# A change to a kernel

A Trainium2 kernel in raw Bass. Each change is traced through the code before it is run; then its result is given, and at the end why.

## The inputs

From the reference program:

~~~python
D_MODEL = 1024
BATCH = 1
SEQ = 256
DEPTH = 2
N_EVEN = (DEPTH + 1) // 2
N_ODD = DEPTH // 2
DN_ALPHA = (2.0 * DEPTH) ** 0.25
DN_BETA = (8.0 * DEPTH) ** -0.25
LN_EPS = 1e-5
NEG = -1e30
Q_BLOCK = 128
GM_WIDTH = D_MODEL // 2
GM_GROUPS = 4
GM_GROUP_DIM = GM_WIDTH // GM_GROUPS
GM_CHUNK = 128
MLA_HEADS = 8
MLA_NOPE = 64
MLA_ROPE = 32
MLA_V = 64
MLA_Q_RANK = D_MODEL // 4
MLA_KV_RANK = D_MODEL // 8
ROPE_BASE = 10000.0
AB_IN = 2 * GM_WIDTH + MLA_Q_RANK + MLA_KV_RANK + MLA_ROPE
AB_MIX = GM_WIDTH + MLA_HEADS * MLA_V
AB_SPLITS = (GM_WIDTH, 2 * GM_WIDTH, 2 * GM_WIDTH + MLA_Q_RANK,
             2 * GM_WIDTH + MLA_Q_RANK + MLA_KV_RANK)
NSA_HEADS = 16
NSA_GROUPS = 2
NSA_HPG = NSA_HEADS // NSA_GROUPS
NSA_DH = 64
NSA_CMP_LEN = 32
NSA_CMP_STRIDE = 16
NSA_CMP_HIDDEN = 256
NSA_SEL_LEN = 64
NSA_TOPK = 8
NSA_SEL_QBLOCK = 64
NSA_WINDOW = 512
NSA_BRANCHES = 3
NSA_KV = NSA_GROUPS * NSA_DH
C_MIX = NSA_HEADS * NSA_DH
NSA_FORCE = 1e4
MOE_GROUPS = 4
def setup_inputs(seed=0):
    out = dict(first_inputs(seed))
    for name, value in second_inputs(seed + 1).items():
        if name != "x":
            out[name + "_2"] = value
    return out
def setup_inputs(seed=0):
    import zlib
    import numpy as np
    out = dict(_drawn_inputs(seed))
    spreads = {}
    factors = {'ab_gm_ln_b': 7.038,
     'ab_mla_q_norm': 5.566,
     'ab_mla_kv_norm': 3.625,
     'c_cmp_pos': 3.972,
     'c_gate_b': 5.108,
     'moe_b_rg': 5.027,
     'moe_b_re': 5.488,
     'norm_mix_2': 7.652,
     'norm_ffn_2': 3.483,
     'attn_q_norm_2': 8.0,
     'attn_k_norm_2': 8.0,
     'moe_b_rg_2': 7.678,
     'moe_b_re_2': 6.547,
     'final_norm_2': 2.834}
    for name, (base, spread) in spreads.items():
        noise = np.random.default_rng([zlib.crc32(name.encode()), seed]).standard_normal(out[name].shape)
        drawn = base * np.exp(spread * noise) if base else spread * noise
        out[name] = __import__('jax').numpy.asarray(drawn.astype(out[name].dtype))
    for name, factor in factors.items():
        out[name] = (out[name] * factor).astype(out[name].dtype)
    return out
~~~

## The kernel

This version passes the check below. Parts that the changes do not touch are left out, as marked.

~~~python
from contextlib import ExitStack
import numpy as np
import concourse.bass as bass
from concourse import mybir
F32 = mybir.dt.float32
I32 = mybir.dt.int32
ALU = mybir.AluOpType
ACT = mybir.ActivationFunctionType
AX = mybir.AxisListType
P = 128
D = 1024
TOK = 256
TT = TOK // P
KC = D // P
# ... lines 15 to 17 left out
SLOT = 4096
# ... lines 19 to 22 left out
SIDE = P // CAP
# ... lines 24 to 32 left out
LN_EPS, RMS_EPS = 1e-5, 1e-6
CONSTS = 9
class Phase:
    def __init__(self, kind, layer, fn=0):
        self.kind, self.layer, self.fn = kind, layer, fn
        self.slot0 = 0
        self.moe = 0
        self.xt = 0
# ... lines 41 to 47 left out
def run_parts(fn, i):
    if fn == FN1:
        return [(i // 2, 2 * (i % 2), 0), (i // 2, 2 * (i % 2) + 1, 0)]
    half, w, pair = (i // 4, i // 2 % 2, i % 2) if i < 8 else ((i - 8) // 2, 2, i % 2)
# ... lines 52 to 54 left out
        self.slot, self.use, self.after = slot, use, after
def ring_places(plan):
    places = []
    last = {}
    uses = [0] * DEEP
    for ph in plan:
# ... lines 61 to 76 left out
def build_model(nc, a, out, plan):
    at = ring_places(plan)
    with ExitStack() as ctx:
        def sb(name, shape, dt=F32):
            return ctx.enter_context(nc.sbuf_tensor(name, shape, dt))
        def sem(name):
            return ctx.enter_context(nc.semaphore(name))
        ring = sb("ring", [P, RING, SLOT])
        X = sb("X", [P, TT, D])
        XT = sb("XT", [P, KC, TOK])
        HM = sb("HM", [P, TT, D])
        gain = sb("gain", [P, D])
        shift = sb("shift", [P, D])
# ... lines 90 to 96 stand in the diff
        work = sb("work", [P, 11248])
        wr = sb("wr", [P, KC, 4 + NE])
        br = sb("br", [4 + NE, 1])
        ident = sb("ident", [P, P])
        ones = sb("ones", [P, P])
        zeros = sb("zeros", [P, P])
        before = sb("before", [P, P])
# ... lines 104 to 107 left out
        stat = sb("stat", [P, 64])
# ... lines 109 to 111 left out
        acc = ctx.enter_context(nc.psum_tensor("acc", [P, TT, D], F32))
        pa = ctx.enter_context(nc.psum_tensor("pa", [P, 2, 512], F32))
        pb = ctx.enter_context(nc.psum_tensor("pb", [P, 2, 512], F32))
# ... lines 115 to 117 left out
        full = [sem(f"slot{i}_full") for i in range(DEEP)]
        freed = sem("slot_freed")
        h_ready = sem("h_ready")
        xt_ps = sem("xt_ps")
        xt_ready = sem("xt_ready")
# ... lines 123 to 129 left out
        var_ready = sem("var_ready")
# ... lines 131 to 136 left out
        S = {}
# ... lines 138 to 148 left out
        def slot(q):
            i = at[q].slot
            return ring[:, i, :] if i < RING else lent[i - RING]
        def slot_wait(eng, q):
            eng.wait_ge(full[at[q].slot], FILL * at[q].use)
# ... lines 154 to 160 left out
        def bc(v, shape):
            return v.to_broadcast(shape)
# ... lines 163 to 182 left out
        def input_wait(eng, ph, t=TT - 1):
# ... lines 184 to 188 left out
        def transpose_tensor(pe, src, ph=None):
# ... lines 190 to 199 left out
        def transpose_vector(dve, n, dst):
            dve.wait_ge(xt_ps, 2 * n + 2)
            nc.vector.tensor_copy(dst[:, :, P:TOK], by_chunk(pb)).then_inc(xt_ready, 1)
# ... lines 203 to 217 left out
        def pow_pool(pool, cols, eps=None):
            n = served.next()
            pool.wait_ge(var_ready, n)
            x = stat[:, cols]
            if eps is not None:
                nc.gpsimd.tensor_scalar(x, x, eps, None, ALU.add).then_inc(eps_added, 1)
                pool.wait_ge(eps_added, n)
            else:
                pool.sem_inc(eps_added, 1)
            nc.gpsimd.tensor_tensor(x, x, half[:, 0:cols.stop - cols.start], ALU.pow).then_inc(rstd_ready, 1)
        def tile_pows(pool, eps, between=None):
# ... lines 229 to 232 left out
        def rstd_wait(dve):
            dve.wait_ge(rstd_ready, awaited.next())
        def ln_vector(dve, ph, link, mixed=False):
# ... lines 236 to 254 left out
        def mod_of(i):
            return mod[:, i * D:(i + 1) * D]
        def square_scalar(act, x, col, to=junk, ready=var_ready):
# ... lines 258 to 260 left out
        def squares_scalar(act, first, to=junk):
# ... lines 262 to 372 left out
        def router_vector(dve, ph, link):
# ... lines 374 to 397 left out
            v.tensor_tensor(dif, l2, l1, ALU.subtract).then_inc(rexp_in, 1)
# ... lines 399 to 417 left out
            dve.sem_inc(extra_ready, 1)
        def whole_sync(sp, ph, g):
            names = moe_names(ph)
            for i in range(moe_slots(ph.fn)):
                q = ph.slot0 + g * moe_slots(ph.fn) + i
                if at[q].after is None and at[q].slot >= RING:
                    lent_wait(sp, ph, at[q].slot)
                w, j, half = run_parts(ph.fn, i)[0]
                src = names[w][g * SIDE + j:g * SIDE + j + 2].rearrange("j (h p r) f -> h p j (r f)", h=ph.fn // FN1, p=P)[half]
                slot_free(sp, q)
                sp.dma_start(slot(q).rearrange("p (j f) -> p j f", j=2), src).then_inc(full[at[q].slot], FILL)
        def lent_wait(sp, ph, i):
            mixer = plan[ph.i - 1]
            if i == DEEP - 1 and ph.fn == FN2:
# ... lines 432 to 440 stand in the diff
            n = moe_slots(ph.fn)
            n_down = ph.fn // P
            rows = SLOT // (2 * SIDE * ph.fn)
            for i in range(n):
                dst = slot_of(i)
                wait_free(i)
                if i < n - n_down:
                    for m, w in enumerate((gate, up)):
                        h = ph.fn // FN1
                        per = moe_slots(ph.fn) - n_down
                        src = w[ex].rearrange("j (h p c r) f -> h c p j (r f)", h=h, p=P, r=rows)[i * h // per, i % (per // h)]
                        sp.dma_start(dst[:, m * SLOT // 2:(m + 1) * SLOT // 2].rearrange("p (j f) -> p j f", j=SIDE), src).then_inc(fills(i), inc)
                else:
                    for m in range(2):
                        c = i - (n - n_down)
                        src = down[bass.ds(g * SIDE + m * 2, 2)].rearrange("j (h p c) f -> h c p j f", p=P, c=2)[c // 2, c % 2]
                        sp.dma_start(dst[:, m * SLOT // 2:(m + 1) * SLOT // 2].rearrange("p (j f) -> p j f", j=2), src).then_inc(fills(i), inc)
# ... lines 458 to 496 left out
        def round_tensor(pe, ph, r, t, wait_full, free, slot_of, whole=False):
# ... lines 498 to 624 left out
        def moe_other(eng, ph, body, last=False):
# ... lines 626 to 670 left out
        MODC = 6 * D // 512
# ... lines 672 to 676 left out
        c_mod = work[:, 9200:9200 + 2 * D]
        d_bank = acc[:, 0, 512:D]
        cond_ready, cond_silu = sem("cond_ready"), sem("cond_silu")
        part_copied, row_ps, row_copied, sel_ready = sem("part_copied"), sem("row_ps"), sem("row_copied"), sem("selectors_ready")
        work_free = sem("work_free")
        bias_loaded = sem("bias_loaded")
        rows_moved = [sem(f"rows_moved{i}") for i in range(2)]
        def rows_count(layer, n):
            done = 0
            for l in range(layer + 1):
                for m in range(n % 2, MODC if l < layer else n + 1, 2):
# ... lines 688 to 693 stand in the diff
            for n in range(MODC):
                q = ph.slot_mod + n
                dst = slot(q).rearrange("p (k c) -> p k c", k=KC)
                src = w[:, n * 512:(n + 1) * 512].rearrange("(k p) c -> p k c", p=P)
                slot_fill(sp, q, [(dst[:, 0:4, :], src[:, 0:4, :]), (dst[:, 4:8, :], src[:, 4:8, :])])
        def cond_vector(dve, layer):
            nc.vector.memset(d_cond, 0.0).then_inc(cond_ready, 1)
        def cond_scalar(act, ph, layer):
            act.wait_ge(cond_ready, layer + 1)
            nc.scalar.activation(d_cond[:, :, 0:2], raw[:, :].rearrange("p (c k) -> p k c", c=2), ACT.Silu).then_inc(cond_silu, 1)
        def between(block, ph, layer, early):
            def step(eng, i):
                n = early + i // 2
                if i % 2 and n < MODC:
                    block(eng, ph, layer, n, early)
            return step
        def block_tensor(pe, ph, layer, n, early):
            if n == 0:
                pe.wait_ge(cond_silu, layer + 1)
            else:
                pe.wait_ge(part_copied, MODC * layer + n)
            q = ph.slot_mod + n
            slot_wait(pe, q)
            w = slot(q).rearrange("p (k c) -> p k c", k=KC)
            for r in range(2):
                for j in range(SIDE):
                    k = SIDE * r + j
                    last = nc.tensor.matmul(d_bank[j * CAP:(j + 1) * CAP, :], d_cond[:, k, :], w[:, k, :], start=(r == 0), stop=(r == 1))
            last.then_inc(freed, 1)
        def block_scalar(act, ph, layer, n, early):
            act.wait_ge(freed, ph.slot_mod + n + 1)
            if n >= 2:
                act.wait_ge(rows_moved[n % 2], rows_count(layer, n - 2))
            nc.scalar.copy(d_part(n, early), d_bank).then_inc(part_copied, 1)
        def rows_pool(pool, layer, early):
            if layer:
                pool.wait_ge(row_ps, MODC + CTXC)
            pool.dma_start(mod_rows[64:64 + MODC, :], a["b_mod_2"][layer].rearrange("(n c) -> n c", c=512)).then_inc(bias_loaded, 16)
            for n in range(MODC):
                pool.wait_ge(part_copied, MODC * layer + n + 1)
                part = d_part(n, early)
                pool.dma_start(mod_rows[4 * n:4 * n + 4, :], part[0:P:CAP, :]).then_inc(rows_moved[n % 2], 16)
                if layer == 0 and n < CTXC:
                    pool.dma_start(mod_rows[48 + 4 * n:52 + 4 * n, :], part[1:P:CAP, :]).then_inc(rows_moved[n % 2], 16)
# ... lines 738 to 756 left out
        def mod_scalar(act, ph):
            act.wait_ge(work_free, ph.layer + 1)
            for lo, hi in ((0, N_SHIFT_SCALE), (N_SHIFT_SCALE, MODC + CTXC)):
                nc.scalar.copy(d_sel[:, lo:hi, :], bc(select[:, lo:hi].unsqueeze(2), [P, hi - lo, P])).then_inc(sel_ready, 1)
            if ph.layer == 0:
# ... lines 762 to 765 left out
                for t in range(TT):
                    nc.scalar.mul(g_cx[:, t, :], ctx_in[:, t, :], stat[:, 34 + t:35 + t]).then_inc(cx_normed, 1)
            for i, n in enumerate(mod_blocks(ph)):
# ... lines 769 to 771 left out
                dst = mod[:, n * 512:(n + 1) * 512] if n < MODC else c_mod[:, (n - MODC) * 512:(n - MODC + 1) * 512]
                nc.scalar.copy(dst, mod_bank(i)).then_inc(row_copied, 1)
# ... lines 774 to 777 left out
        def stream_sync(sp, w, q0, n, kk, width):
            for i in range(n):
                dst = slot(q0 + i)[:, 0:kk * width].rearrange("p (k c) -> p k c", k=kk)
                src = weights_of(w, slice(0, width), kk, i)
# ... lines 782 to 785 left out
        t_e = area.take(2, 2 * 512)
        t_m = area.take(2, 4)
        t_s = area.take(2, 4)
        s_done, s_masked, s_max, s_exp = sem("scores_done"), sem("scores_masked"), sem("scores_max"), sem("scores_exp")
        s_sumr, s_norm, s_pt, s_ptc, s_pv = sem("sum_inverse"), sem("weights_ready"), sem("weights_ps"), sem("weights_copied"), sem("values_done")
# ... lines 791 to 798 stand in the diff
            n0, n = ph.att0, ph.natt
            for i in range(n + 3):
                if i < n:
                    if i >= 2:
                        pe.wait_ge(s_exp, n0 + i - 1)
                    for dst, lhs, rhs in sp["scores"](i, s_banks(i)):
                        last = nc.tensor.matmul(dst, lhs, rhs, start=True, stop=True)
                    last.then_inc(s_done, 1)
                j = i - 2
                if 0 <= j < n:
                    pe.wait_ge(s_norm, n0 + j + 1)
                    if j >= 1:
                        pe.wait_ge(s_ptc, n0 + j)
                    for dst, src in sp["blocks"]:
                        last = nc.tensor.transpose(acc[:, 1, dst:dst + P], sp["e"][:, j % 2, src:src + P], ident[:, :])
                    last.then_inc(s_pt, 1)
                j = i - 3
# ... lines 816 to 823 stand in the diff
                if sp["extra"]:
                    sp["extra"](pe, i)
        def att_scalar(act, ph, sp):
            n0, n = ph.att0, ph.natt
            w = len(sp["blocks"]) * P
            for i in range(n + 3):
                if i < n:
                    act.wait_ge(s_max, n0 + i + 1)
                    if i >= 2:
                        act.wait_ge(s_pt, n0 + i - 1)
                    flat = s_banks(i)[:, :, :].rearrange("p a c -> p (a c)")
                    for lo, k, width in sp["rows"]:
                        for u in range(2):
                            c = slice(u * 512 + lo, u * 512 + lo + width)
                            last = nc.scalar.activation(sp["e"][:, i % 2, c], flat[:, c], ACT.Exp, bias=t_m[:, i % 2, k + u:k + u + 1],
                                                        accum_out=t_s[:, i % 2, k + u:k + u + 1])
                    last.then_inc(s_exp, 1)
                j = i - 2
                if 0 <= j < n:
                    act.wait_ge(s_pt, n0 + j + 1)
                    if j >= 2:
                        act.wait_ge(s_pv, n0 + j - 1)
                    nc.scalar.copy(sp["pt"][:, j % 2, 0:w], acc[:, 1, 0:w]).then_inc(s_ptc, 1)
# ... lines 847 to 853 stand in the diff
            n0, n = ph.att0, ph.natt
            v = nc.vector
            for i in range(n + 1):
# ... lines 857 to 871 left out
                if j >= 0:
                    dve.wait_ge(s_exp, n0 + j + 1)
                    sums = t_s[:, j % 2, 0:2 * len(sp["rows"])]
                    v.reciprocal(sums, sums).then_inc(s_sumr, 1)
                    dve.wait_ge(s_sumr, n0 + j + 1)
                    if sp["gate"]:
                        sums = sums.rearrange("p (t u) -> p t u", u=2)
                        v.tensor_tensor(sums, sums, sp["gate"](j), ALU.mult).then_inc(s_gated, 1)
                        dve.wait_ge(s_gated, j + 1)
                    for lo, k, width in sp["rows"]:
# ... lines 882 to 887 stand in the diff
                for c in range(KC):
                    if t == 0 and c % 4 == 0:
                        slot_wait(pe, q0 + c // 4)
                    w = slot(q0 + c // 4).rearrange("p (k c) -> p k c", k=4)[:, c % 4, :]
                    for h in range(2):
                        last = nc.tensor.matmul(acc[:, t, h * 512:(h + 1) * 512], XT[:, c, t * P:(t + 1) * P], w[:, h * 512:(h + 1) * 512],
                                                start=(c == 0), stop=(c == KC - 1))
                    if c == 3 and t == 1:
                        last.then_inc(freed, 1)
                if t == 0:
                    last.then_inc(mix_done, 1)
            last.then_inc(freed, 1)
            pe.wait_ge(freed, q0 + 2)
            pe.sem_inc(mix_done, 1)
        NH, HD, NKV = 16, 64, 4
# ... lines 903 to 905 left out
        g_k = work[:, 0:2048].rearrange("p (t j u e) -> p t j u e", t=4, j=NKV, u=2)
        g_hct = area.take(KC, TOK)
        g_q = g_hct
        g_v = area.take(4, NKV * HD)
        g_tmp = area.take(D)
        area.at = 8480
        g_root = area.take(48)
        g_turn = area.take(TT, 2, 2, 2, HD // 2)
        g_rope = rope[:, :].rearrange("p (t s a e) -> p t s a e", t=TT, s=2, a=2)
# ... lines 915 to 1020 stand in the diff
                    for u in range(2):
# ... lines 1022 to 1080 stand in the diff
        f_copied = [sem(f"dft_copied{i}") for i in range(2)]
        def fourier_sync(sp, ph):
            stream_sync(sp, a["fourier_w_o_2"][0], ph.slot0, 2, 4, D)
        def ahead_pool(pool, ph):
            if plan[ph.i + 1].layer == 0:
                pool.wait_ge(phase_done, ph.i)
# ... lines 1087 to 1093 stand in the diff
            cx = stat[:, 34:34 + TT]
            nc.gpsimd.tensor_scalar(cx, cx, RMS_EPS, None, ALU.add).then_inc(cx_rstd, 1)
            pool.wait_ge(cx_rstd, 1)
            nc.gpsimd.tensor_tensor(cx, cx, half[:, 0:TT], ALU.pow).then_inc(cx_rstd, 1)
# ... lines 1098 to 1100 left out
        def fourier_tensor(pe, ph):
            input_wait(pe, ph)
            pe.wait_ge(f_loaded, 16)
# ... lines 1104 to 1120 left out
        def fourier_scalar(act, ph):
            for c in range(1, KC, 2):
# ... lines 1123 to 1125 left out
                nc.scalar.mul(f_a[:, c, TOK:], ps[:, TOK:], -1.0).then_inc(f_copied[1], 1)
            act.wait_ge(f_done, 1)
            nc.scalar.copy(XT[:, 0:4, :], acc[:, 0, :].rearrange("p (k c) -> p k c", c=TOK)).then_inc(s_out, 1)
# ... lines 1129 to 1142 left out
        NM, NOPE, ROPE, MV = 8, 64, 32, 64
        HQ = NOPE + ROPE
        GW = D // 2
        NGM = GW // P
# ... lines 1147 to 1193 left out
        def ab_spec():
            def scores(i, banks):
                for t in range(TT):
                    for u in range(2):
                        w = (t + 1) * P
                        yield banks[:, u, t * P:t * P + w], b_qt[:, 2 * i + u, t * P:(t + 1) * P], b_kt[:, 2 * i + u, 0:w]
            def values(i, weights):
                for t in range(TT):
                    for u in range(2):
# ... lines 1203 to 1209 stand in the diff
            stream_sync(sp, a["ab_w_o"][0], ph.slot0 + 4, 2, 4, D)
        def ab_pool(pool, ph):
            pool.wait_ge(consts, CONSTS)
            nc.gpsimd.memset(b_qt[HQ:P, :, :], 0.0).then_inc(pad_cleared, 1)
# ... lines 1214 to 1222 left out
        def ab_tensor(pe, ph):
            transpose_tensor(pe, X, ph)
            pe.wait_ge(xt_ready, 2 * (ph.xt + 1))
            for k in range(KC):
                q = ph.slot0 + k // 2
                if k % 2 == 0:
                    slot_wait(pe, q)
                w = slot(q)[:, 0:2 * AB_IN].rearrange("p (k c) -> p k c", k=2)[:, k % 2, :]
                fl = dict(start=(k == 0), stop=(k == KC - 1), skip_group_check=True)
# ... lines 1232 to 1234 left out
                for t in range(TT):
                    lat = XT[:, k, t * P:(t + 1) * P]
                    nc.tensor.matmul(acc[:, t, 0:GW], lat, w[:, GW:2 * GW], **fl)
                    last = nc.tensor.matmul(acc[:, t, 512:512 + LAT], lat, w[:, 2 * GW:AB_IN], **fl)
                if k % 2:
                    last.then_inc(freed, 1)
# ... lines 1241 to 1367 left out
            def rotate(dst1, dst2, x1, x2, cos, sin, u1, u2):
                link(v.tensor_tensor(u1, x1, sin, ALU.mult))
                link(v.tensor_tensor(u2, x2, sin, ALU.mult))
                link(v.tensor_tensor(dst1, x1, cos, ALU.mult))
                link(v.tensor_tensor(dst2, x2, cos, ALU.mult))
                link(v.tensor_tensor(dst1, dst1, u2, ALU.subtract))
                link(v.tensor_tensor(dst2, dst2, u1, ALU.add))
# ... lines 1375 to 1401 left out
        SH, SG, SD = 16, 2, 64
        CL, CS = 32, 16
        NB = TOK // CS - CL // CS + 1
# ... lines 1405 to 1407 left out
        CC = CL * SD // P
# ... lines 1409 to 1438 left out
        def nsa_spec(extra=None):
            def scores(i, banks):
                pair, br = i // 2, i % 2
# ... lines 1442 to 1446 left out
            def values(i, weights):
                pair, br = i // 2, i % 2
                g = 2 * pair // (SH // SG)
                dst = [acc[u * SD:(u + 1) * SD, 0, 0:TOK] for u in range(2)]
                if br == 0:
                    for u in range(2):
                        yield dst[u], n_vc[:, g, :], n_pct[:, 2 * pair + u, :], True, False
                for t in range(TT):
                    for u in range(2):
# ... lines 1456 to 1462 stand in the diff
            stream_sync(sp, a["c_w_in"][0], ph.slot0, 4, 2, C_IN)
            for i, w in enumerate((a["c_w_ck1"][0], a["c_w_cv1"][0])):
                stream_sync(sp, w, ph.slot0 + 4 + i, 1, CC, HID)
            w_mod_sync(sp, ph, 0)
            stream_sync(sp, a["c_w_o"][0], ph.slot_mod + MODC, 2, 4, D)
        def nsa_pool(pool, ph):
            pool.wait_ge(phase_done, ph.i)
            for dst, src in ((n_w2[:, 0, :, :], a["c_w_ck2"][0].rearrange("(c p) n -> p c n", p=P)),
# ... lines 1471 to 1477 stand in the diff
                pool.dma_start(dst, src).then_inc(small, 16)
            nc.gpsimd.memset(n_open, 1.0).then_inc(n_opened, 1)
            nc.gpsimd.memset(n_shut, 0.0).then_inc(n_opened, 1)
            pool.wait_ge(n_opened, 2)
# ... lines 1482 to 1491 left out
        def nsa_tensor(pe, ph):
            transpose_tensor(pe, X, ph)
            pe.wait_ge(xt_ready, 2 * (ph.xt + 1))
            def w_of(k):
                return slot(ph.slot0 + k // 2)[:, 0:2 * C_IN].rearrange("p (k c) -> p k c", k=2)[:, k % 2, :]
            for k in range(KC):
                if k % 2 == 0:
                    slot_wait(pe, ph.slot0 + k // 2)
# ... lines 1500 to 1708 left out
        def _(dve):
# ... lines 1710 to 1713 left out
            for ph in plan:
                if ph.kind == "moe":
# ... lines 1716 to 1718 left out
                    if ph.i + 1 < len(plan) and plan[ph.i + 1].kind == "mod":
                        dve.sem_inc(work_free, 1)
# ... lines 1721 to 1727 left out
                dve.sem_inc(phase_done, 1)
                if ph.i + 1 < len(plan) and ph.fn == FN1 and plan[ph.i + 1].kind == "mod":
                    dve.sem_inc(x_ready, TT)
            if final:
                dve.wait_ge(ln_loaded, 32 * (last_ph.ln + 2))
                for t in range(TT):
                    rstd_wait(dve)
                    nc.vector.scalar_tensor_tensor(X[:, t, :], X[:, t, :], stat[:, 32 + t:33 + t], gain[:, :], ALU.mult, ALU.mult).then_inc(result_ready, 1)
def make_plan(kinds):
    plan = []
    slot = 0
    moe = xt = h = ln = small = att = out_ = masked = rows = mix = x = 0
    for i, (kind, layer, fn) in enumerate(kinds):
        ph = Phase(kind, layer, fn)
        ph.i = i
# ... lines 1743 to 1745 left out
        ph.narrow = sum(q.fn == FN1 for q in plan)
        ph.slot0, ph.moe, ph.xt, ph.h, ph.ln, ph.att0, ph.out0, ph.masked0 = slot, moe, xt, h, ln, att, out_, masked
        ph.natt = {"ab": 4, "nsa": 16, "gqa": 16}.get(kind, 0)
# ... lines 1749 to 1755 stand in the diff
        moe += kind == "moe"
        xt += {"mod": 0, "fourier": 0, "gqa": 2}.get(kind, 1)
        att += ph.natt
        out_ += ph.nout
        masked += ph.natt if kind in ("ab", "nsa") else 0
        ln += kind not in ("mod", "gqa")
        ph.lnh = h
        h += block1
        ph.mix = mix
# ... lines 1765 to 1767 left out
        ph.x0 = x
# ... lines 1769 to 1816 left out
~~~

## The check

Each version is built for the chip and then run in the instruction-level simulator with its race detector on. The run must end, and the outputs must be finite and agree with the reference within bounds. A version can fail by a data race, a semaphore race, a deadlock, NaN or inf, wrong values, a read of memory that it has not written, or a refusal by the build. The simulator fills memory that was never written with NaN and refuses most reads of bytes that still belong to an earlier tile.

## Change 1, to the kernel above

~~~diff
--- before.py
+++ after.py
@@ -90,7 +90,7 @@
         mod = sb("mod", [P, 6 * D])
         mod_rows = sb("mod_rows", [P, 512])
         select = sb("select", [P, 16])
-        early = sb("early", [P, D])
+        early_rows = sb("early", [P, D])
         raw = sb("raw", [P, 2 * KC])
         rope = sb("rope", [P, TT * 64])
         hgain = sb("hgain", [P, 2, 64])
@@ -432,9 +432,9 @@
                 sp.wait_ge(h_ready, TT * ph.h)
             else:
                 sp.wait_ge(s_out, mixer.out0 + mixer.nout)
-                if mixer.kind in ("nsa", "gqa"):
+                if mixer.kind == "nsa":
                     for n in (MODC - 2, MODC - 1):
-                        sp.wait_ge(rows_moved[n % 2], rows_count(mixer.kind == "gqa", n))
+                        sp.wait_ge(rows_moved[n % 2], rows_count(0, n))
         def round_sync(sp, ph, g, wait_free, fills, slot_of, inc):
             gate, up, down = moe_names(ph)
             ex = bass.ds(g * SIDE, SIDE)
@@ -688,6 +688,8 @@
                     done += 32 if l == 0 and m < CTXC else 16
             return done
         def d_part(n, early):
+            if early is None:
+                return early_rows[:, n % 2 * 512:(n % 2 + 1) * 512]
             return work[:, 5120 + n % 2 * 512:5632 + n % 2 * 512] if n >= early else XT[:, 2 * (n % 2):2 * (n % 2) + 2, :].rearrange("p k c -> p (k c)")
         def w_mod_sync(sp, ph, layer):
             w = a["w_mod_2"][layer]
@@ -791,8 +793,8 @@
         s_gated, s_out = sem("gated_inverse"), sem("heads_copied")
         def s_banks(i):
             return (pa, pb)[i % 2]
-        CAUSAL = dict(e=t_e, rows=[(0, 0, P), (P, 2, TOK)], blocks=[(0, 0), (P, P), (2 * P, 512), (3 * P, 512 + P), (512, TOK), (512 + P, 512 + TOK)])
-        WHOLE = dict(e=HM, rows=[(0, 0, 512)], blocks=[(b * P, b * P) for b in range(8)])
+        CAUSAL = dict(e=t_e, places=1, extra_vector=None, rows=[(0, 0, P), (P, 2, TOK)], blocks=[(0, 0), (P, P), (2 * P, 512), (3 * P, 512 + P), (512, TOK), (512 + P, 512 + TOK)])
+        WHOLE = dict(e=t_e, places=2, rows=[(0, 0, 512)], blocks=[(b * P, b * P) for b in range(8)])
         def pair_rows(v, lo, w):
             return v.rearrange("p (u c) -> p u c", u=2)[:, :, lo:lo + w]
         def att_tensor(pe, ph, sp):
@@ -816,8 +818,8 @@
                 if j >= 0:
                     pe.wait_ge(s_ptc, n0 + j + 1)
                     done = j // sp["per_pair"]
-                    if j % sp["per_pair"] == 0 and done:
-                        pe.wait_ge(s_out, ph.out0 + ph.nout - n // sp["per_pair"] + done)
+                    if j % sp["per_pair"] == 0 and done >= sp["places"]:
+                        pe.wait_ge(s_out, ph.out0 + ph.nout - n // sp["per_pair"] + done - sp["places"] + 1)
                     for dst, lhs, rhs, first, end in sp["values"](j, sp["pt"][:, j % 2, :]):
                         last = nc.tensor.matmul(dst, lhs, rhs, start=first, stop=end, skip_group_check=True)
                     last.then_inc(s_pv, 1)
@@ -847,7 +849,8 @@
                 j = i - 3
                 if j >= 0 and j % sp["per_pair"] == sp["per_pair"] - 1:
                     act.wait_ge(s_pv, n0 + j + 1)
-                    nc.scalar.copy(sp["out"][:, j // sp["per_pair"], :], acc[:, 0, 0:TOK]).then_inc(s_out, 1)
+                    to, heads = sp["out"](j // sp["per_pair"])
+                    nc.scalar.copy(to, heads).then_inc(s_out, 1)
                 if sp["extra"]:
                     sp["extra"](act, i)
         def att_vector(dve, ph, sp):
@@ -882,6 +885,8 @@
                         x = pair_rows(sp["e"][:, j % 2, :], lo, width)
                         last = v.tensor_tensor(x, x, bc(t_s[:, j % 2, k:k + 2].unsqueeze(2), [P, 2, width]), ALU.mult)
                     last.then_inc(s_norm, 1)
+                if sp["extra_vector"]:
+                    sp["extra_vector"](dve, i)
         def out_tensor(pe, ph, q0):
             pe.wait_ge(s_out, ph.out0 + ph.nout)
             for t in range(TT):
@@ -915,106 +920,142 @@
         g_kt = work[:, 9200:11248].rearrange("p (j t) -> p j t", j=NKV)
         cx_loaded, cx_var, cx_rstd, cx_normed = sem("context_loaded"), sem("context_squares"), sem("context_rstd"), sem("context_normed")
         cx_ready, q_copied = sem("context_ready"), sem("q_copied")
-        g_sq = [g_tmp, XT[:, 4:8, :].rearrange("p k c -> p (k c)")]
-        q_squared = sem("queries_squared")
-        qk_var, qk_root = sem("qk_squares"), sem("qk_roots")
-        qk_ready, qkt_ps, qkt_copied = sem("qk_ready"), sem("qkt_ps"), sem("qkt_copied")
-        G_EARLY = 3
-        def gqa_spec(extra=None):
+        g_sq = [shift[:, :], t_e[:, 0, :]]
+        kv_done, q_done, q_squared = sem("keys_values_done"), sem("queries_done"), sem("queries_squared")
+        k_ready, kt_ps, kt_copied = sem("keys_ready"), sem("keys_t_ps"), sem("keys_t_copied")
+        q_ready, qt_ps, qt_copied = sem("queries_ready"), sem("queries_t_ps"), sem("queries_t_copied")
+        PAIRS = NH // 2
+        def gqa_spec(extra=None, extra_vector=None):
             def scores(i, banks):
-                pair, t = i // TT, i % TT
+                t, pair = i // PAIRS, i % PAIRS
                 for u in range(2):
                     r = slice(u * HD, (u + 1) * HD)
                     yield banks[:, u, :], g_q[r, pair, t * P:(t + 1) * P], g_kt[r, 2 * pair // (NH // NKV), :]
             def values(i, weights):
-                pair, t = i // TT, i % TT
-                j = 2 * pair // (NH // NKV)
+                j = 2 * (i % PAIRS) // (NH // NKV)
                 for b in range(4):
                     for u in range(2):
-                        yield (acc[u * HD:(u + 1) * HD, 0, t * P:(t + 1) * P], g_v[:, b, j * HD:(j + 1) * HD],
+                        yield (acc[u * HD:(u + 1) * HD, 0, i % 2 * P:(i % 2 + 1) * P], g_v[:, b, j * HD:(j + 1) * HD],
                                weights[:, (4 * u + b) * P:(4 * u + b + 1) * P], b == 0, b == 3)
-            return dict(WHOLE, scores=scores, values=values, masked=False, gate=None, per_pair=TT, extra=extra, out=XT,
-                        pt=work[:, 0:2048].rearrange("p (a c) -> p a c", a=2))
+            def out(n):
+                t, pair = n // PAIRS, n % PAIRS
+                return XT[:, pair, t * P:(t + 1) * P], acc[:, 0, n % 2 * P:(n % 2 + 1) * P]
+            return dict(WHOLE, scores=scores, values=values, masked=False, gate=None, per_pair=1, extra=extra, extra_vector=extra_vector,
+                        out=out, pt=work[:, 0:2048].rearrange("p (a c) -> p a c", a=2))
+        BLOCK_AT = {i: n for n, i in enumerate([1, 2, 3, 4, *range(7, MODC + 3)])}
+        TURN_AT = {5: 0, 6: 1}
+        def second_heads(h):
+            return acc[:, 0, 512:D].rearrange("p (k c) -> p k c", c=P), g_q[:, 4 * h:4 * h + 4, P:TOK]
         def gqa_sync(sp, ph):
             stream_sync(sp, a["attn_w_qkv_2"][0], ph.slot0, 4, 2, D + 2 * NKV * HD)
             w_mod_sync(sp, ph, 1)
             stream_sync(sp, a["attn_w_o_2"][0], ph.slot_mod + MODC, 2, 4, D)
         def gqa_pool(pool, ph):
             tile_pows(pool, RMS_EPS)
-            rows_pool(pool, 1, G_EARLY)
+            pow_pool(pool, slice(32, 48))
+            for t in range(TT):
+                pow_pool(pool, slice(16 * t, 16 * t + 16))
+            rows_pool(pool, 1, None)
             next_router_pool(pool, ph)
         def gqa_tensor(pe, ph):
+            def w_of(k):
+                return slot(ph.slot0 + k // 2)[:, 0:3072].rearrange("p (k c) -> p k c", k=2)[:, k % 2, :]
             transpose_tensor(pe, HM, ph)
+            pe.wait_ge(xt_ready, 2 * (ph.xt + 1))
+            for k in range(KC):
+                if k % 2 == 0:
+                    slot_wait(pe, ph.slot0 + k // 2)
+                for t in range(TT):
+                    last = nc.tensor.matmul(acc[:, 0, t * 512:(t + 1) * 512], XT[:, k, t * P:(t + 1) * P], w_of(k)[:, D:D + 512],
+                                            start=(k == 0), stop=(k == KC - 1))
+            last.then_inc(kv_done, 1)
             pe.wait_ge(cx_ready, 1)
-            pe.wait_ge(xt_ready, 2 * (ph.xt + 1))
             transpose_tensor(pe, g_cx)
             pe.wait_ge(xt_ready, 2 * (ph.xt + 2))
             for k in range(KC):
-                q = ph.slot0 + k // 2
-                if k % 2 == 0:
-                    slot_wait(pe, q)
-                w = slot(q)[:, 0:3072].rearrange("p (k c) -> p k c", k=2)[:, k % 2, :]
                 for t in range(TT):
-                    fl = dict(start=(k == 0), stop=(k == KC - 1))
-                    lat = XT[:, k, t * P:(t + 1) * P]
-                    for h in range(2):
-                        nc.tensor.matmul(acc[:, t, h * 512:(h + 1) * 512], lat, w[:, h * 512:(h + 1) * 512], **fl)
-                    nc.tensor.matmul(pa[:, t, :], lat, w[:, D:D + 512], **fl)
-                    last = nc.tensor.matmul(pb[:, t, :], g_hct[:, k, t * P:(t + 1) * P], w[:, D:D + 512], **fl)
-                if k % 2:
-                    last.then_inc(freed, 1)
-            pe.wait_ge(q_copied, TT)
-            for n in range(G_EARLY):
-                block_tensor(pe, ph, 1, n, G_EARLY)
-            pe.wait_ge(part_copied, MODC + G_EARLY)
-            for t in range(TT):
-                pe.wait_ge(qk_ready, t + 1)
-                for c in range(KC):
-                    last = nc.tensor.transpose(acc[:, c // 4, (c % 4) * TOK + t * P:(c % 4) * TOK + (t + 1) * P],
-                                               HM[:, t, c * P:(c + 1) * P], ident[:, :])
-            pe.wait_ge(qk_ready, TT + 1)
+                    last = nc.tensor.matmul(pa[:, t, :], g_hct[:, k, t * P:(t + 1) * P], w_of(k)[:, D:D + 512],
+                                            start=(k == 0), stop=(k == KC - 1))
+            last.then_inc(kv_done, 1)
+            for k in range(KC):
+                for h in range(2):
+                    last = nc.tensor.matmul(acc[:, 1, h * 512:(h + 1) * 512], XT[:, k, 0:P], w_of(k)[:, h * 512:(h + 1) * 512],
+                                            start=(k == 0), stop=(k == KC - 1))
+            last.then_inc(q_done, 1)
+            pe.wait_ge(k_ready, 1)
             for j in range(NKV):
                 for t in range(4):
                     last = nc.tensor.transpose((pa, pb)[j // 2][:, j % 2, t * P:(t + 1) * P],
                                                work[:, (t * NKV + j) * P:(t * NKV + j + 1) * P], ident[:, :])
-            last.then_inc(qkt_ps, 1)
-            pe.wait_ge(qkt_copied, 2)
-            att_tensor(pe, ph, gqa_spec(between(block_tensor, ph, 1, G_EARLY)))
+            last.then_inc(kt_ps, 1)
+            for k in range(KC):
+                for h in range(2):
+                    last = nc.tensor.matmul(acc[:, 0, h * 512:(h + 1) * 512], XT[:, k, P:TOK], w_of(k)[:, h * 512:(h + 1) * 512],
+                                            start=(k == 0), stop=(k == KC - 1))
+                if k % 2:
+                    last.then_inc(freed, 1)
+            pe.wait_ge(q_ready, 1)
+            for c in range(KC):
+                last = nc.tensor.transpose(acc[:, 1, c * P:(c + 1) * P], HM[:, 0, c * P:(c + 1) * P], ident[:, :])
+            last.then_inc(qt_ps, 1)
+            pe.wait_ge(kt_copied, 2)
+            pe.wait_ge(qt_copied, 2)
+            pe.wait_ge(q_copied, TT)
+            def extra(pe, i):
+                if i in BLOCK_AT:
+                    if i == 7:
+                        pe.wait_ge(qt_copied, 4)
+                    block_tensor(pe, ph, 1, BLOCK_AT[i], None)
+                if i in TURN_AT:
+                    h = TURN_AT[i]
+                    if h == 0:
+                        pe.wait_ge(part_copied, MODC + 4)
+                        pe.wait_ge(q_ready, 2)
+                    else:
+                        pe.wait_ge(qt_copied, 3)
+                    for c in range(4):
+                        last = nc.tensor.transpose(second_heads(h)[0][:, c, :], HM[:, 1, (4 * h + c) * P:(4 * h + c + 1) * P], ident[:, :])
+                    last.then_inc(qt_ps, 1)
+            att_tensor(pe, ph, gqa_spec(extra))
             out_tensor(pe, ph, ph.slot_mod + MODC)
         def gqa_scalar(act, ph):
             transpose_scalar(act, ph.xt, XT)
             transpose_scalar(act, ph.xt + 1, g_hct)
             cond_scalar(act, ph, 1)
+            act.wait_ge(q_done, 1)
+            nc.scalar.activation(g_sq[0], acc[:, 1, :], ACT.Square).then_inc(q_squared, 1)
+            nc.scalar.copy(HM[:, 0, :], acc[:, 1, :]).then_inc(q_copied, 1)
+            act.wait_ge(kt_ps, 1)
+            nc.scalar.copy(g_kt[:, 0:2, :], pa[:, :, :]).then_inc(kt_copied, 1)
+            nc.scalar.copy(g_kt[:, 2:4, :], pb[:, :, :]).then_inc(kt_copied, 1)
             act.wait_ge(freed, ph.slot0 + 4)
-            for t in range(TT):
-                nc.scalar.activation(g_sq[t], acc[:, t, :], ACT.Square).then_inc(q_squared, 1)
-                nc.scalar.copy(HM[:, t, :], acc[:, t, :]).then_inc(q_copied, 1)
-            for n in range(G_EARLY):
-                block_scalar(act, ph, 1, n, G_EARLY)
-                if n == 0:
-                    act.wait_ge(qk_var, 1)
-                    nc.scalar.activation(g_root, stat[:, 0:48], ACT.Sqrt).then_inc(qk_root, 1)
-            for n in (G_EARLY - 2, G_EARLY - 1):
-                act.wait_ge(rows_moved[n % 2], rows_count(1, n))
-            act.wait_ge(qkt_ps, 1)
-            nc.scalar.mul(g_q[:, 0:4, :], acc[:, 0, :].rearrange("p (k c) -> p k c", c=TOK), HD ** -0.5)
-            nc.scalar.copy(g_kt[:, 0:2, :], pa[:, :, :]).then_inc(qkt_copied, 1)
-            att_scalar(act, ph, gqa_spec(between(block_scalar, ph, 1, G_EARLY)))
+            nc.scalar.activation(g_sq[1], acc[:, 0, :], ACT.Square).then_inc(q_squared, 1)
+            nc.scalar.copy(HM[:, 1, :], acc[:, 0, :]).then_inc(q_copied, 1)
+            act.wait_ge(qt_ps, 1)
+            nc.scalar.mul(g_q[:, 0:4, 0:P], acc[:, 1, 0:512].rearrange("p (k c) -> p k c", c=P), HD ** -0.5).then_inc(qt_copied, 1)
+            def extra(act, i):
+                if i in BLOCK_AT:
+                    block_scalar(act, ph, 1, BLOCK_AT[i], None)
+                if i in TURN_AT:
+                    turned, to = second_heads(TURN_AT[i])
+                    act.wait_ge(qt_ps, 2 + TURN_AT[i])
+                    nc.scalar.mul(to, turned, HD ** -0.5).then_inc(qt_copied, 1)
+            att_scalar(act, ph, gqa_spec(extra))
         def gqa_vector(dve, ph, link):
             v = nc.vector
             cond_vector(dve, 1)
             dve.wait_ge(small, ph.small)
             dve.wait_ge(row_copied, ph.rows0 - MODC + N_SHIFT_SCALE)
-            link(v.scalar_tensor_tensor(shift[:, :], mod_of(1), 1.0, early[:, :], ALU.add, ALU.mult))
-            link(v.scalar_tensor_tensor(c_mod[:, D:], c_mod[:, D:], 1.0, early[:, :], ALU.add, ALU.mult))
+            link(v.scalar_tensor_tensor(shift[:, :], mod_of(1), 1.0, early_rows[:, :], ALU.add, ALU.mult))
+            link(v.scalar_tensor_tensor(c_mod[:, D:], c_mod[:, D:], 1.0, early_rows[:, :], ALU.add, ALU.mult))
             for t in range(TT):
                 modulate_vector(dve, link, 0, t, TT * (ph.h - 1) + t + 1)
+            transpose_vector(dve, ph.xt, XT)
             dve.wait_ge(cx_normed, TT)
             for t in range(TT):
                 link(v.tensor_tensor(g_cx[:, t, :], g_cx[:, t, :], c_mod[:, D:], ALU.mult))
                 link(v.tensor_tensor(g_cx[:, t, :], g_cx[:, t, :], c_mod[:, 0:D], ALU.add))
             dve.sem_inc(cx_ready, 1)
-            transpose_vector(dve, ph.xt, XT)
             transpose_vector(dve, ph.xt + 1, g_hct)
             for w in range(2):
                 for c in range(2):
@@ -1022,59 +1063,70 @@
                         g = hgain[:, w, :].rearrange("p (a u e) -> p a u e", a=2, u=2)[:, :, u, :]
                         link(v.tensor_tensor(g_turn[:, :, w, c, u, :].rearrange("p t (a e) -> p t a e", a=2), g_rope[:, :, c, :, :],
                                              bc(g.unsqueeze(1), [P, TT, 2, 16]), ALU.mult))
-            dve.wait_ge(freed, ph.slot0 + 4)
-            for i, bank in enumerate((pa, pb)):
+            for i, bank in enumerate((acc[:, 0, :].rearrange("p (t c) -> p t c", t=TT), pa)):
+                dve.wait_ge(kv_done, i + 1)
+                link(v.tensor_copy(g_k[:, 2 * i:2 * i + 2, :, 0, :], bank[:, :, 0:256].rearrange("p t (j e) -> p t j e", j=NKV)))
                 link(v.tensor_copy(g_v[:, 2 * i:2 * i + 2, :], bank[:, :, 256:512]))
-                link(v.tensor_copy(g_k[:, 2 * i:2 * i + 2, :, 0, :], bank[:, :, 0:256].rearrange("p t (j e) -> p t j e", j=NKV)))
             keys = work[:, 0:2048].rearrange("p (n u e) -> p n u e", u=2, e=HD)[:, :, 0, :]
-            for t in range(TT):
-                dve.wait_ge(q_squared, t + 1)
-                link(v.tensor_reduce(stat[:, 16 * t:16 * t + 16], g_sq[t].rearrange("p (h e) -> p h e", e=HD), AX.X, ALU.add))
-            sq = g_sq[0].rearrange("p (h e) -> p h e", e=HD)
+            sq = g_tmp.rearrange("p (h e) -> p h e", e=HD)
             link(v.tensor_tensor(sq, keys, keys, ALU.mult))
             link(v.tensor_reduce(stat[:, 32:48], sq, AX.X, ALU.add))
-            link(v.tensor_scalar(stat[:, 0:48], stat[:, 0:48], 1.0 / HD, RMS_EPS, ALU.mult, ALU.add))
-            dve.sem_inc(qk_var, 1)
-            dve.wait_ge(qk_root, 1)
-            rs, x = g_root, stat[:, 0:48]
-            link(v.reciprocal(rs, rs))
-            link(v.tensor_tensor(x, x, rs, ALU.mult))
-            link(v.tensor_tensor(x, x, rs, ALU.mult))
-            link(v.tensor_scalar(x, x, -0.5, 1.5, ALU.mult, ALU.add))
-            link(v.tensor_tensor(x, x, rs, ALU.mult))
+            v.tensor_scalar(stat[:, 32:48], stat[:, 32:48], 1.0 / HD, RMS_EPS, ALU.mult, ALU.add).then_inc(var_ready, 1)
             def rotate(x, t, w):
                 n = x.shape[1]
                 x5 = x.rearrange("p h (a u e) -> p h a u e", a=2, u=2)
                 x1, x2 = x5[:, :, :, 0, :], x5[:, :, :, 1, :]
                 turn = [[bc(g_turn[:, t, w, c, u, :].rearrange("p (a e) -> p a e", a=2).unsqueeze(1), [P, n, 2, 16]) for u in range(2)] for c in range(2)]
                 u1, u2 = (g_tmp[:, o:o + 32 * n].rearrange("p (h a e) -> p h a e", h=n, a=2) for o in (0, 512))
-                link(v.tensor_tensor(u1, x1, turn[1][0], ALU.mult))
-                link(v.tensor_tensor(u2, x2, turn[1][1], ALU.mult))
-                link(v.tensor_tensor(x1, x1, turn[0][0], ALU.mult))
-                link(v.tensor_tensor(x2, x2, turn[0][1], ALU.mult))
-                link(v.tensor_tensor(x1, x1, u2, ALU.subtract))
-                link(v.tensor_tensor(x2, x2, u1, ALU.add))
-            for t in range(TT):
-                dve.wait_ge(q_copied, t + 1)
-                x = HM[:, t, :].rearrange("p (h e) -> p h e", e=HD)
-                link(v.tensor_tensor(x, x, bc(stat[:, 16 * t:16 * t + 16].unsqueeze(2), [P, 16, HD]), ALU.mult))
-                rotate(x, t, 0)
-                dve.sem_inc(qk_ready, 1)
+                return [lambda: v.tensor_tensor(u1, x1, turn[1][0], ALU.mult),
+                        lambda: v.tensor_tensor(u2, x2, turn[1][1], ALU.mult),
+                        lambda: v.tensor_tensor(x1, x1, turn[0][0], ALU.mult),
+                        lambda: v.tensor_tensor(x2, x2, turn[0][1], ALU.mult),
+                        lambda: v.tensor_tensor(x1, x1, u2, ALU.subtract),
+                        lambda: v.tensor_tensor(x2, x2, u1, ALU.add)]
+            rstd_wait(dve)
             link(v.tensor_tensor(keys, keys, bc(stat[:, 32:48].unsqueeze(2), [P, 16, HD]), ALU.mult))
             for t in range(TT):
-                rotate(keys[:, t * NKV:(t + 1) * NKV, :], t, 1)
+                for step in rotate(keys[:, t * NKV:(t + 1) * NKV, :], t, 1):
+                    link(step())
             own = keys[:, TT * NKV:, :]
             link(v.tensor_tensor(own, own, bc(hgain[:, 1, :].unsqueeze(1), [P, TT * NKV, HD]), ALU.mult))
-            link(v.tensor_copy(work[:, 0:2048].rearrange("p (n u e) -> p n u e", u=2, e=HD)[:, :, 1, :], keys))
-            dve.sem_inc(qk_ready, 1)
-            dve.wait_ge(qkt_ps, 1)
-            v.tensor_scalar(g_q[:, 4:8, :], acc[:, 1, :].rearrange("p (k c) -> p k c", c=TOK), HD ** -0.5, None, ALU.mult)
-            v.tensor_copy(g_kt[:, 2:4, :], pb[:, :, :]).then_inc(qkt_copied, 1)
-            att_vector(dve, ph, gqa_spec())
+            v.tensor_copy(work[:, 0:2048].rearrange("p (n u e) -> p n u e", u=2, e=HD)[:, :, 1, :], keys).then_inc(k_ready, 1)
+            def spread(t):
+                dve.wait_ge(q_squared, t + 1)
+                cols = stat[:, 16 * t:16 * t + 16]
+                link(v.tensor_reduce(cols, g_sq[t].rearrange("p (h e) -> p h e", e=HD), AX.X, ALU.add))
+                v.tensor_scalar(cols, cols, 1.0 / HD, RMS_EPS, ALU.mult, ALU.add).then_inc(var_ready, 1)
+            def heads(t):
+                return HM[:, t, :].rearrange("p (h e) -> p h e", e=HD)
+            def scale(t):
+                return v.tensor_tensor(heads(t), heads(t), bc(stat[:, 16 * t:16 * t + 16].unsqueeze(2), [P, 16, HD]), ALU.mult)
+            spread(0)
+            rstd_wait(dve)
+            dve.wait_ge(q_copied, 1)
+            link(scale(0))
+            for step in rotate(heads(0), 0, 0):
+                link(step())
+            dve.sem_inc(q_ready, 1)
+            spread(1)
+            dve.wait_ge(qt_ps, 1)
+            v.tensor_scalar(g_q[:, 4:8, 0:P], acc[:, 1, 512:D].rearrange("p (k c) -> p k c", c=P), HD ** -0.5, None, ALU.mult).then_inc(qt_copied, 1)
+            later = rotate(heads(1), 1, 0)
+            def extra(dve, i):
+                if i == 0:
+                    rstd_wait(dve)
+                    dve.wait_ge(q_copied, TT)
+                    link(scale(1))
+                elif i <= 3:
+                    link(later[2 * i - 2]())
+                    link(later[2 * i - 1]())
+                    if i == 3:
+                        dve.sem_inc(q_ready, 1)
+            att_vector(dve, ph, gqa_spec(extra_vector=extra))
             mixed_vector(dve, ph, link)
         GD = D // 4
         area = Area(work)
-        f_tab = early[:, :].rearrange("p (t s n) -> p t s n", t=TT, s=2)
+        f_tab = early_rows[:, :].rearrange("p (t s n) -> p t s n", t=TT, s=2)
         f_a = area.take(KC, 2 * TOK)
         f_loaded = sem("dft_tables_loaded")
         f_ps, f_done = sem("dft_ps"), sem("dft_done")
@@ -1087,7 +1139,9 @@
                 pool.dma_start(ctx_in, a["ctx_2"][0].rearrange("(t p) d -> p t d", p=P)).then_inc(cx_loaded, 16)
             else:
                 pool.wait_ge(cx_ready, 1)
-                pool.dma_start(early[:, :].rearrange("p (t n) -> p t n", t=TT), a["dft"].rearrange("(t p) n -> p t n", p=P)).then_inc(f_loaded, 16)
+                for n in (MODC - 2, MODC - 1):
+                    pool.wait_ge(rows_moved[n % 2], rows_count(1, n))
+                pool.dma_start(early_rows[:, :].rearrange("p (t n) -> p t n", t=TT), a["dft"].rearrange("(t p) n -> p t n", p=P)).then_inc(f_loaded, 16)
                 gain_pool(pool, plan[ph.i + 2].ln, a["norm_mix_2"][1])
         def context_pow(pool):
             pool.wait_ge(cx_var, TT)
@@ -1203,7 +1257,7 @@
                         w = TOK - t * P
                         yield (acc[u * MV:(u + 1) * MV, 0, t * P:TOK], b_vals[:, t, (2 * i + u) * MV:(2 * i + u + 1) * MV],
                                weights[:, t * 512 + u * w:t * 512 + (u + 1) * w], t == 0, t == 1)
-            return dict(CAUSAL, scores=scores, values=values, masked=True, gate=None, per_pair=1, extra=None, out=XT[:, NGM:KC, :],
+            return dict(CAUSAL, scores=scores, values=values, masked=True, gate=None, per_pair=1, extra=None, out=lambda n: (XT[:, NGM + n, :], acc[:, 0, 0:TOK]),
                         pt=work[:, 4096:6144].rearrange("p (a c) -> p a c", a=2))
         def ab_sync(sp, ph):
             stream_sync(sp, a["ab_w_in"][0], ph.slot0, 4, 2, AB_IN)
@@ -1456,7 +1510,7 @@
                         w = TOK - t * P
                         yield (dst[u][:, t * P:TOK], n_v[:, t, br * 2 * P + g * SD:br * 2 * P + (g + 1) * SD],
                                weights[:, t * 512 + u * w:t * 512 + (u + 1) * w], False, br == 1 and t == 1)
-            return dict(CAUSAL, scores=scores, values=values, masked=True, per_pair=2, extra=extra, out=XT,
+            return dict(CAUSAL, scores=scores, values=values, masked=True, per_pair=2, extra=extra, out=lambda n: (XT[:, n, :], acc[:, 0, 0:TOK]),
                         pt=work[:, 9200:11248].rearrange("p (a c) -> p a c", a=2),
                         gate=lambda i: n_gate[:, :, (i % 2 + 1) * SH + i // 2 * 2:(i % 2 + 1) * SH + i // 2 * 2 + 2])
         def nsa_sync(sp, ph):
@@ -1471,7 +1525,7 @@
                              (n_w2[:, 1, :, :], a["c_w_cv2"][0].rearrange("(c p) n -> p c n", p=P)),
                              (n_pos, a["cmp_pos_cols"]), (n_gb, a["c_gate_b"][0].partition_broadcast(P))):
                 pool.dma_start(dst, src).then_inc(small, 16)
-            for dst, src in ((raw[:, :], a["cond"]), (early[:, :], a["norm_mix_2"][0].partition_broadcast(P)),
+            for dst, src in ((raw[:, :], a["cond"]), (early_rows[:, :], a["norm_mix_2"][0].partition_broadcast(P)),
                              (rope[:, :].rearrange("p (t e) -> p t e", t=TT), a["rope_axes"].rearrange("(t p) e -> p t e", p=P)),
                              (hgain[:, 0, :], a["attn_q_norm_2"][0].partition_broadcast(P)),
                              (hgain[:, 1, :], a["attn_k_norm_2"][0].partition_broadcast(P))):
@@ -1749,7 +1803,7 @@
         ph.slot_mod = slot + {"nsa": 6, "gqa": 4}.get(kind, 0)
         ph.rows0 = rows
         rows += {0: 16, 1: 12}[layer] if kind == "mod" else 0
-        ph.nout = {"ab": 5, "nsa": 8, "gqa": 8, "fourier": 2}.get(kind, 0)
+        ph.nout = {"ab": 5, "nsa": 8, "gqa": 16, "fourier": 2}.get(kind, 0)
         small += 16 * {"ab": 0, "nsa": 9, "moe": 0, "gqa": 0, "fourier": 0, "mod": 0}[kind]
         ph.small = small
         slot += ph.slots()
~~~

### Trace

1. Hunks in order.
   - `early` becomes `early_rows`.
   - `lent_wait` drops its gqa `rows_moved` waits.
   - `d_part` gets an `early is None` branch onto `early_rows`.
   - `CAUSAL` and `WHOLE` gain `places`; `WHOLE` moves `e` from HM to `t_e`; `CAUSAL` gets `extra_vector=None`.
   - `att_tensor` relaxes its `s_out` wait by `places`.
   - `att_scalar` takes destination and source from `sp["out"]`.
   - `att_vector` calls `extra_vector`.
   - The gqa phase is rewritten: new semaphores, keys before queries, pool pow in place of Sqrt, the second query tile turned inside attention, heads in `acc[:, 0, i % 2 * P:...]`.
   - `ahead_pool` waits on `rows_moved` before the DFT load.
   - ab and nsa get `out` lambdas; gqa `nout` goes from 8 to 16.

2. `early_rows` contents. The gain is read by the two `scalar_tensor_tensor(... early_rows ...)` at the head of `gqa_vector`. The first overwrite is `block_scalar` n=0 at attention i=1, behind PE's `pe.wait_ge(qt_copied, 2)`, which needs a later vector instruction, so the reads come first. Parts alternate between columns 0:512 and 512:1024, and n>=2 waits `rows_moved[n % 2]` for n-2. The DFT load waits for parts 10 and 11. With the parts gone from work and XT, the dropped `lent_wait` loop has nothing to protect. Closed.

3. Pool counters. Does `tile_pows` at the head of `gqa_pool` take the new `var_ready` increments? If it served a norm after attention, `rows_pool` behind it could not move parts, and `block_scalar` n=2 would already block the passing kernel. So it serves the earlier norm. After it come three `pow_pool` calls on 32:48, 0:16 and 16:32; the vector increments in that order: keys, `spread(0)`, `spread(1)`. The three `rstd_wait` calls match. The declared width of `half`, now read 16 columns wide, is in left-out lines.

4. Early PE order. Own keys and values go to `acc[:, 0, :]` (banks 0 and 1), context ones to `pa`, the first query tile to `acc[:, 1, :]`. The vector drains the key banks after `kv_done` 1 and 2 and raises `k_ready`; only then does PE write key transposes into pa/pb and the second query tile into `acc[:, 0]`. ACT squares and copies `acc[:, 1]` before `q_copied` 1, and the vector raises `q_ready` only after that wait, so the turn into `acc[:, 1]` is ordered. `freed` still rises four times. Closed.

5. Scratch. `shift` receives the square after `q_done`, past the modulation reads. `t_e[:, 0, :]` receives the second square; `spread(1)` reduces it before the vector produces the first `s_max`, hence before `exp(0)` overwrites it. `g_tmp` stays with the vector during attention, since parts no longer go to work columns. Closed by vector program order with `link` and the `s_max` wait.

6. Is there a deadlock in the interleaved turns?
   - `BLOCK_AT` maps i=1..4 to n=0..3 and i=7..14 to n=4..11: twelve blocks.
   - At i=5 PE waits `part_copied` MODC+4, given by ACT at i=4, and `q_ready` 2, given by the vector at i=3. Vector trip 3 needs only `s_done` 4 and `s_exp` 3, both available.
   - At i=6 PE waits `qt_copied` 3, from ACT at i=5.
   - At i=7 it waits 4, from ACT at i=6. Scores i=8, the first to read the second tile, come after that.
   - No cycle appears. `second_heads` uses bank 1, shared with `d_bank`, and each change of owner has a wait.

7. Heads output counts. With `per_pair=1`, `done` equals j. PE waits `s_out >= out0 + 16 - 16 + j - 2 + 1`, that is out0+j-1. For j=2 that is one copy (head 0 gone); for j=3, two; for j=15, fourteen. Column half `j % 2` is free of its previous tenant, so bytes do not overlap. The halves for t=0 and t=1 land in `XT[:, pair, t * P:...]` as `out_tensor` reads them. Values are right if the accesses are legal.

8. Which banks are these halves in? `acc[:, 0, 0:128]` and `acc[:, 0, 128:256]` are bytes 0–511 and 512–1023 of the same 2 KiB bank. Each output uses partitions 0–63 and 64–127, so all four quadrants. Is PE's write of head j ordered against ACT's read of head j-1?
   - ACT trip i=j+2 first issues `copy(sp["pt"]...).then_inc(s_ptc, 1)` for j, then `nc.scalar.copy(to, heads)` for i-3 = j-1.
   - PE trip i=j+3 starts values(j) after `pe.wait_ge(s_ptc, n0 + j + 1)`, met by that pt copy, plus `s_out >= out0+j-1`, which covers heads 0..j-2 only.
   - So nothing makes values(j) wait for the copy of head j-1.

9. Middle trip, j=4. ACT at i=6 completes pt(4), raising `s_ptc` to n0+5, and then reads head 3 from columns 128:256. PE at i=7 needs `s_exp` n0+6 for scores 7, met at ACT trip 5; `s_norm` n0+6 for transposes j=5, a vector matter; and `s_ptc` n0+5 for those transposes, the very pt(4) increment. TURN h=1 at PE i=6 waited only on `qt_copied` 3, from ACT trip 5. No wait names head 3's copy, so PE's matmuls into columns 0:128 may run while ACT reads columns 128:256.

10. Could another chain close it? At j=5, PE trip 8 follows `pe.wait_ge(qt_copied, 4)`, an ACT mul issued at trip 6 after head 3's copy, which does not cover head 4. At j=1, `done >= 2` is false, so values(1) has no `s_out` wait at all; head 0's copy is at ACT trip 3, right behind pt(1). Block waits in `BLOCK_AT` trips come after values in PE order and refer to the preceding ACT trip. For the last, j=15, PE needs head 13 copied while head 14's copy follows pt(15). The pair stays unordered.

11. Is a same-bank access on disjoint columns a fault? The Trainium skill's PSUM page says a TensorE write and a ScalarE read in one bank and 32-partition quadrant raise PSUM_COLLISION even at disjoint columns, and that semaphores must guard by bank and quadrant. The old gqa with `per_pair=TT` drained both halves before the next pair's first matmul, so it kept that rule; places=2 gives it up. The `start=True` clear touches only bits, so it does no harm to head j-1's data.

12. Remaining hunks. For ab and nsa, places=1 reduces the wait to its former value, and the lambdas give the same addresses. `nout`=16 agrees with sixteen increments. Operands are legal: pool touches only `stat`, and ACT and the vector read PSUM.

13. Forecast. Counts, waits and values close, and no cycle is found. The open place is `acc[:, 0, n % 2 * P:...]`: PE writes head j in the bank from which ACT reads head j-1, unordered on every trip from j=1. That points to a PSUM bank conflict, first met in gqa attention. The doubt is whether the detector judges by bank or by bytes, since the bytes themselves are disjoint.

Verdict before the run: it fails with a data race (chance of passing: 45 in 100).

### Result

The version failed with a data race.

~~~text
PsumBankConflict: PSUM bank conflict (core 0): PE WRITE(acc) and the earlier Activation READ(acc) both use PSUM bank 0, partitions 0-31, and nothing orders them: the earlier instruction is Activation instruction #263 and engine PE is only synchronized with Activation instructions through #262.
Prior Instruction I-9326 : ACT TensorCopy wait:S[values_done]>=21 out=[dt.float32@XT_set:[[2048, 128], [1, 128]]] in=[dt.float32@acc_set:[[2048, 128], [1, 128]]]  update:S[heads_copied]++1
Current Instruction I-5331 :  PE Matmult wait:S[weights_copied]>=22 out=[dt.float32@acc_set+128:[[2048, 64], [1, 128]]] in=[dt.float32@work_set+1024:[[11248, 128], [1, 128]], dt.float32@work_set+4096:[[11248, 128], [1, 64]]] start_tensor_calc=True stop_tensor_calc=False tile_size=(128, 64) tile_position=(0, 0) 
~~~

## Trying a fix

Step 8 found it. ACT #263, waiting `values_done>=21`, copies head 0; PE's matmul at `weights_copied>=22` starts head 1 at column 128, synchronized only through #262. Both use bank 0. Every other bank is occupied, so `places=2` in `WHOLE` is the faulty entry; one place restores the wait.

~~~diff
--- before.py
+++ after.py
@@ -795,5 +795,5 @@
             return (pa, pb)[i % 2]
         CAUSAL = dict(e=t_e, places=1, extra_vector=None, rows=[(0, 0, P), (P, 2, TOK)], blocks=[(0, 0), (P, P), (2 * P, 512), (3 * P, 512 + P), (512, TOK), (512 + P, 512 + TOK)])
-        WHOLE = dict(e=t_e, places=2, rows=[(0, 0, 512)], blocks=[(b * P, b * P) for b in range(8)])
+        WHOLE = dict(e=t_e, places=1, rows=[(0, 0, 512)], blocks=[(b * P, b * P) for b in range(8)])
         def pair_rows(v, lo, w):
             return v.rearrange("p (u c) -> p u c", u=2)[:, :, lo:lo + w]
~~~

Values(j) now waits for `s_out` at out0+j, the copy of head j-1. ACT issues that copy on trip j+2, needing only values(j-1) from PE trip j+2, so PE trip j+3 closes no cycle. The alternating columns and the sixteen counts stay valid. The first stop came at head 1, so later turns, blocks and the DFT load are untested; a hidden fault there, or in left-out buffer layouts, is the main risk. Chance of passing: 82 in 100.

The patched version passed the check.

The run confirms that `places=1` cures the bank conflict without a deadlock in the simulator; it was not run on a chip. It gives up the overlap of values(j) with head j-1's copy; `places` is now one everywhere. "Every other bank is occupied" overstates: bank 1 is idle on trips 15 to 18. "needing only values(j-1)" omits that ACT trip's `s_max` and `s_pt` waits, already met by then.

## Why change 1 failed

The unit is a bank and quadrant, so disjoint columns do not separate the accesses; the message and the Trainium skill's PSUM page both say so. Before the change, `per_pair=TT` and `and done:` made PE wait for the copy of both halves before the next pair. An overlapping run on a chip would be harmed: the PSUM page gives `PSUM_COLLISION` and mostly wrong data for the reader.

The trace in hindsight. Steps 8 and 11 decided it: step 8 found the missing wait, and step 11 applied the bank and quadrant rule. Step 10 had the reported pair.

Step 10 is false in "refer to the preceding ACT trip". At i=1 block 0 waits on `cond_silu`, and at i=7 block 4 waits for `part_copied` MODC+4, raised at ACT trip 4. Both refer to ACT work before the preceding trip, so the finding stands.

Step 12 is false in "pool touches only `stat`": the pow also reads `half`. Step 3's start and the width of `half` rested on left-out lines.

The failing run settles step 13's doubt: the checker judges by bank. The patched version's pass bears out step 6, that the interleaved turns hold no deadlock, also with the added waits.

To carry over. When a change lets one engine fill a second part of a PSUM accumulator while another engine still reads the first, check whether both parts lie in one bank and quadrant, and whether a wait covers the reader's last copy and not an earlier instruction of that engine.
